# RWKV-style mixing layer with token pooling, decode rows and squared-ReLU MLP

A Trainium2 kernel in Tile, and a series of changes to it. Each change is traced through the code, then its result is given.

The kernel takes 1,024 prompt tokens and 8 decode tokens as `xT`, in four column blocks (`SEG`) and two halves (`HALF`). `token_block` splits each scaled block into a high and a low F32R part and computes its inverse norm `rs`. `project` multiplies the parts with split weights in PSUM, and its `use` callback scales the result by `rs`. `ORDER` fixes the order in which projections (R), per-unit preparation (S), inverses (I), state chains (C), pooling (P), the later tokens (T) and the second low-rank pass (L) are coded; the output projection, the residual in `x1` and the MLP follow. Tile generates all waits from the recorded reads and writes, and tiles of one tag take that tag's slots in the order of their first writes.

## The inputs

The reference program's inputs, by name, type and shape:

~~~text
x_prompt: float32 [1, 1024, 1024]
x_sample: float32 [8, 1, 1024]
state_wkv: float32 [1, 8, 8, 64, 64]
state_shift: float32 [1, 8, 1, 1792]
state_pool: float32 [1, 8, 15, 512]
norm1_g: float32 [1, 1024]
w_in: float32 [1, 1024, 2304]
shift_mu: float32 [1, 1792]
pool_w: float32 [1, 4, 128, 128]
pool_scale: float32 [1, 512]
w0: float32 [1, 512]
w_lora_up: float32 [1, 64, 512]
a0: float32 [1, 512]
a_lora_up: float32 [1, 64, 512]
g_lora_up: float32 [1, 128, 512]
k_k: float32 [1, 512]
k_a: float32 [1, 512]
r_k: float32 [1, 8, 64]
ln_x_g: float32 [1, 512]
ln_x_b: float32 [1, 512]
w_out: float32 [1, 1024, 1024]
norm2_g: float32 [1, 1024]
w_up: float32 [1, 1024, 4096]
w_down: float32 [1, 4096, 1024]
norm_f_g: float32 [1024]
~~~

## The kernel

This version passes the check below. Parts that the changes do not touch are left out, as marked.

~~~python
from contextlib import ExitStack
import numpy as np
import concourse.bass as bass
from concourse import mybir
F32 = mybir.dt.float32
F32R = mybir.dt.float32r
AF = mybir.ActivationFunctionType
ALU = mybir.AluOpType
AX = mybir.AxisListType
PSUM = bass.MemoryType.PSUM
DRAM = bass.MemoryType.DRAM
P = 128
D = 1024
NP = 1024
NDEC = 8
T = NP + NDEC
BLK = [(0, 512), (512, 260), (772, 260)]
SEG = [(0, 256), (256, 256), (512, 256), (768, 264)]
HALF = [(0, 512), (512, 520)]
KT = D // P
NJ = 14
BIG = 1.0e38
LEAD = 600
LEADX = 300
LEADS = 1000
LEADW = 0
LEADE = 200
LEADI = 500
LEADJ = 500
NMA = 4
NRKV = 2
NWR = 4
NWH = 6
NX = 2
QUEUE = 1
ORDER = """R0 S0 R1 S1 P00 I0 Q P01 C0 I1 P02 C1 R2 S2 R3 T S3 L I2 R4 C2 I3 R5 C3 S4 S5 I4 R6 C4 I5 R7 C5 S6 S7 I6 P10 C6 I7 P11 P12 D"""
NBV = 4
NSEG = 4
V_G1, V_MU, V_PS, V_A0, V_KK, V_KA, V_RK, V_LG, V_LB, V_G2, V_GF, V_W0 = 0, 8, 22, 26, 30, 34, 38, 42, 46, 50, 58, 66
NVEC = 70
C_ID, C_MS, C_BO, C_CJ, C_ON, C_D = 0, 128, 256, 384, 512, 640
C_RC = C_D + 520
NCONST = C_RC + 64
def shape_constants():
    c = np.zeros((P, NCONST), np.float32)
    p = np.arange(P)
    s = p % 64
    c[:, C_ID:C_ID + 128] = np.eye(P)
    t = np.arange(64)
    c[:, C_MS:C_MS + 64] = s[:, None] < t[None, :]
    c[:, C_MS + 64:C_MS + 128] = s[:, None] <= t[None, :]
    same = (p[:, None] // 64) == (p[None, :] // 64)
# ... lines 53 to 56 left out
    for g, w in enumerate((2, 4, 8, 16)):
        c[:, C_RC + 16 * g:C_RC + 16 * g + 16] = 1.0 / np.minimum(w, np.arange(16) + 1)
    return c
class Unit:
    def __init__(self, hp, half):
        self.hp, self.half = hp, half
        self.nm = f"{hp}_{half}"
class Block:
    def __init__(self, n):
        self.q, self.b = n // 2 % 2, n % 2 + 2 * (n // 4)
        self.nm = f"{self.q}_{self.b}"
        self.U, self.AR, self.RB, self.BKT = {}, {}, {}, {}
def build(nc, tc, I, O, dbg=None):
    with ExitStack() as ctx:
        _build(ctx, nc, tc, I, O, dbg or {})
def _build(ctx, nc, tc, I, O, dbg):
    V, A, PE, SY, GP = nc.vector, nc.scalar, nc.tensor, nc.sync, nc.gpsimd
    def f32(ap):
        return ap.bitcast(F32)
    def act(out, in_, func=AF.Copy, bias=0.0, scale=1.0, **k):
        A.activation(out, in_, func, bias=bias, scale=scale, **k)
    def open_pool(stack, name, bufs=1, **k):
        return stack.enter_context(tc.tile_pool(name=name, bufs=bufs, **k))
    R = (slice(0, 64), slice(64, 128))
    QM = (A, GP, SY)[QUEUE]
    A.preload_act_table_set("natural_log_exp_and_others")
    cp = open_pool(ctx, "const")
    wp = open_pool(ctx, "weights")
    ps_d = open_pool(ctx, "psd", 2, space=PSUM)
    ps_m = open_pool(ctx, "psm", 2, space=PSUM)
    dr = open_pool(ctx, "scratch", space=DRAM)
    mix_d = [[dr.tile([P, HALF[i][1]], F32, name=f"mix{k}_{i}") for i in range(2)] for k in range(KT)]
    cst = cp.tile([P, NCONST], F32, name="cst")
    vec = cp.tile([P, NVEC], F32, name="vec")
    SY.dma_start(vec, I["vecs"])
    ident = cst[:, C_ID:C_ID + 128]
    MS = cst[:, C_MS:C_MS + 128]
    BO = cst[:, C_BO:C_BO + 128]
    CJ = cst[:, C_CJ:C_CJ + 128]
    ON = cst[:, C_ON:C_ON + 128]
    DM = cst[:, C_D:C_D + 520]
    col = lambda base, i: vec[:, base + i:base + i + 1]
    sm = cp.tile([P, 4], F32, name="sm")
    for i, v in enumerate((1e-6, 1e-12, 64e-5, -0.5)):
        V.memset(sm[:, i:i + 1], v)
    EPS6, EPS12, EPSG, MHALF = (sm[:, i:i + 1] for i in range(4))
    ona = cp.tile([P, 26], F32, name="ona")
# ... lines 104 to 108 left out
    def rstd(out, ps, ms, tmp):
        act(ms, ps, AF.Identity, bias=EPS6, scale=1.0 / D)
        act(tmp, ms, AF.Ln)
        act(out, tmp, AF.Exp, scale=-0.5)
        V.tensor_tensor(tmp, out, out, op=ALU.mult)
        V.scalar_tensor_tensor(tmp, tmp, -0.5, ms, ALU.mult, ALU.mult)
        V.scalar_tensor_tensor(out, tmp, 1.5, out, ALU.add, ALU.mult)
    def sigm(out, in_, bias, scale, last_bias=0.0):
        act(out, in_, AF.Exp, bias=bias, scale=scale)
        V.tensor_scalar(out, out, BIG, None, ALU.min)
        act(out, out, AF.Ln, bias=1.0)
        act(out, out, AF.Exp, scale=-1.0, bias=last_bias)
    def weights(src, into=None):
        out = []
        n = int(np.prod(src.shape[1:]))
        for o in range(0, n, 512):
            w = min(512, n - o)
            raw = wp.tile([P, 512], F32, tag="wr", name="wr", bufs=NWR)
            if len(src.shape) > 2:
                GP.dma_start(raw.rearrange("p (m c) -> p m c", c=P), src)
            else:
                GP.dma_start(raw[:, :w], src[:, o:o + w])
            if into:
                h, l = into
            else:
                h = wp.tile([P, 512], F32R, tag="wh", name="wh", bufs=NWH)
                l = wp.tile([P, 512], F32R, tag="wl", name="wl", bufs=NWH)
            with tc.high_priority(offset=LEADW):
                act(h[:, :w], raw[:, :w])
                V.tensor_tensor(l[:, :w], raw[:, :w], f32(h[:, :w]), op=ALU.subtract)
            out += [(h[:, c:c + P], l[:, c:c + P]) for c in range(0, w, P)]
        return out
    def gemm(ps, w, ops):
        n = 3 * len(ops)
        i = 0
        for (h, l), (mh, ml) in zip(w, ops):
            for lhs, rhs in ((h, mh), (h, ml), (l, mh)):
                PE.matmul(ps, lhs, rhs, start=i == 0, stop=i == n - 1)
                i += 1
    st_left, st_x, st_s = ExitStack(), ExitStack(), ExitStack()
    zp = open_pool(st_left, "zp", reuse_waits="tile")
    rcp = open_pool(st_left, "rcp", reuse_waits="tile")
    ps_c = open_pool(st_left, "psc", 1, space=PSUM)
    pcs = ps_c.tile([P, 512], F32, name="pcs")
    ps_i = open_pool(st_left, "psi", 1, space=PSUM)
    ps_y = open_pool(st_left, "psy", 2, space=PSUM)
    s1 = open_pool(st_s, "s1", reuse_waits="tile")
    pp = open_pool(st_x, "pp", side="right", reuse_waits="tile")
    xp = open_pool(st_x, "xp", side="right", reuse_waits="tile")
    big = lambda nm, t="u0": pp.tile([P, 536], F32, tag="p" + t, name=nm)
    X = {}
    def token_block(b):
        c0, n = SEG[b]
        xh = xp.tile([P, KT, 264], F32R, tag="xh", name=f"xh{b}", bufs=NX)
        xl = xp.tile([P, KT, 264], F32R, tag="xl", name=f"xl{b}", bufs=NX)
        rs = xp.tile([P, 264], F32, tag="rs", name=f"rs{b}", bufs=NX)
        X[b] = (xh, xl, rs)
        acc = big(f"acc{b}", "f" if b % 2 else "e")[:, :512].rearrange("p (k t) -> p k t", k=2)
        raw = []
        def parts(k):
            if b == 0:
                xr = big(f"xr{b}_{k}", ("u0", "u1", "d0", "d1")[k // 2])
            elif b == 1:
                xr = s1.tile([P, 512 if k > 2 else 520], F32, tag=("w", "a", "t", "kk")[k // 2], name=f"xr{b}_{k}")
            else:
                xr = wp.tile([P, 512], F32, tag="wr", name=f"xr{b}_{k}", bufs=NWR)
            xr = xr[:, :512].rearrange("p (k t) -> p k t", k=2)
            raw.append(xr)
            SY.dma_start(xr, I["xT"][:, k:k + 2, c0:c0 + 256])
            for i in range(2):
                x, g, h = xr[:, i, :], col(V_G1, k + i), xh[:, k + i, :256]
                act(h, x, scale=g)
                V.scalar_tensor_tensor(xl[:, k + i, :256], x, g, f32(h), ALU.mult, ALU.subtract)
        def square(k):
            xr = raw[k // 2]
            if k:
                act(xr, xr, AF.Square)
                V.tensor_tensor(acc, acc, xr, op=ALU.add)
            else:
                act(acc, xr, AF.Square)
        for k in range(0, KT, 2):
            parts(k)
            if b > 1:
                square(k)
            if b == 0 and k == 2:
                yield
        yield
        if b < 2:
            for k in range(0, KT, 2):
                square(k)
        ss = (ps_i if b < 2 else ps_d).tile([P, 512], F32, tag="i" if b < 2 else "d", name=f"ss{b}")
        for i in range(2):
            PE.matmul(ss[:, :256], ON, acc[:, i, :], start=i == 0, stop=i == 1)
        if b == 3:
            xd, xg = (s1.tile([P, KT, NDEC], F32, tag=x, name=f"xd{x}") for x in ("t", "kk"))
            SY.dma_start(xd, I["xT"][:, :, NP:])
            V.tensor_tensor(xg, xd, vec[:, V_G1:V_G1 + 8].unsqueeze(2).to_broadcast([P, KT, NDEC]), op=ALU.mult)
            act(xh[:, :, 256:264], xg)
            V.tensor_tensor(xl[:, :, 256:264], xg, f32(xh[:, :, 256:264]), op=ALU.subtract)
            V.tensor_tensor(xg, xd, xd, op=ALU.mult)
            V.tensor_reduce(xd[:, 0, :], xg.rearrange("p k b -> p b k"), axis=AX.X, op=ALU.add)
            PE.matmul(ss[:, 256:264], ON, xd[:, 0, :], start=True, stop=True)
        ms, t = (s1.tile([P, 264], F32, tag="pr", name=f"{x}{b}", bufs=3) for x in ("ms", "tt"))
        with tc.high_priority(offset=LEADX if b > 1 else 0):
            rstd(rs[:, :n], ss[:, :n], ms[:, :n], t[:, :n])
        yield
    def project_block(m, w, b, use):
        n = SEG[b][1]
        first = m == 17 and b < 2
        ps = (ps_y if first else ps_d).tile([P, 512], F32, tag="y" if first else "d", name=f"pj{m}_{b}")
        gemm(ps[:, :n], w, [(X[b][0][:, k, :n], X[b][1][:, k, :n]) for k in range(KT)])
        with tc.high_priority(offset=LEADE):
            use(b, n, ps, X[b][2])
    ahead, late = {}, {}
    def project(m, half, use):
        w = ahead.pop(m, None) or weights(I["w_in"][m])
        for b in (2 * half, 2 * half + 1):
            if b in late:
                with tc.high_priority(offset=LEADX):
                    next(late.pop(b))
            project_block(m, w, b, use)
    tailU = zp.tile([P, 4, 23], F32, name="tailU")
    tailS = zp.tile([P, NJ, 9], F32, name="tailS")
    prevT = zp.tile([P, NJ, NDEC], F32, name="prevT")
    carry = zp.tile([P, NJ], F32, name="carry")
    def shifted(j, half, out):
        mu = col(V_MU, j)
        def use(b, n, ps, rs):
            l0 = 256 * (b % 2)
            pr = s1.tile([P, 264], F32, tag="pr", name=f"pr{j}_{b}", bufs=3)
            V.tensor_tensor(pr[:, :n], ps[:, :n], rs[:, :n], op=ALU.mult)
            act(out[:, l0:l0 + n], pr[:, :n], scale=omu[:, j:j + 1])
            d = out[:, l0 + 1:l0 + 256]
            V.scalar_tensor_tensor(d, pr[:, 0:255], mu, d, ALU.mult, ALU.add)
            if b:
                d = out[:, l0:l0 + 1]
                V.scalar_tensor_tensor(d, carry[:, j:j + 1], mu, d, ALU.mult, ALU.add)
            if b < 3:
                act(carry[:, j:j + 1], pr[:, 255:256])
            else:
                d = out[:, l0 + 256:l0 + 264]
                V.scalar_tensor_tensor(d, prevT[:, j, :], mu, d, ALU.mult, ALU.add)
                act(tailS[:, j, :], pr[:, 255:264])
        project(4 + j, half, use)
    wup, aup, lol = (zp.tile([P, 512], F32R, name=x) for x in ("wup", "aup", "lol"))
    glu = zp.tile([P, 512], F32, name="glu")
    Zt = {}
    def low_rank(half):
        n = HALF[half][1]
        z0 = big(f"z0{half}", "f")
        zw, za = (zp.tile([P, 520], F32R, tag=x, name=f"{x}{half}") for x in ("zw", "za"))
        z1 = zp.tile([P, 520], F32, tag="z1", name=f"z1{half}", bufs=2)
        shifted(12, half, z0)
        shifted(13, half, z1)
        sigm(z0[0:64, :n], z0[0:64, :n], 0.0, 2.0)
        V.tensor_scalar(z0[0:64, :n], z0[0:64, :n], -2.0, 1.0, ALU.mult, ALU.add)
        for z, r, q in ((zw, R[0], R[1]), (za, R[1], R[0])):
            act(z[r, :n], z0[r, :n])
            V.tensor_tensor(z[q, :n], z0[r, :n], f32(z[r, :n]), op=ALU.subtract)
        sigm(z1[:, :n], z1[:, :n], 0.0, -1.0)
        Zt[half] = (zw, za, z1)
    def lora_up(ps, w, hp, z, r, cs):
        hcol = slice(hp * P, (hp + 1) * P)
        PE.matmul(ps, w[:, hcol], z[:, cs], start=True, stop=False)
        PE.matmul(ps, lol[r, hcol], z[r, cs], start=False, stop=True)
    dvec = zp.tile([P, 4, 5, NDEC], F32, name="dvec")
    rocol = zp.tile([P, 4, NDEC], F32, name="rocol")
    def rkv(U):
        U.k, U.r, U.v = (s1.tile([P, 520], F32, tag=x, name=f"{x}{U.nm}", bufs=NRKV) for x in "krv")
        for t, base in ((U.k, 4), (U.r, 0), (U.v, 8)):
            shifted(base + U.hp, U.half, t)
    Sf = [zp.tile([P, 2, 64], F32, name=f"Sf{q}") for q in range(2)]
    blocks = [Block(n) for n in range(8)]
    def stage1(U):
# ... lines 283 to 285 left out
        tmp = lambda x, w=512: s1.tile([P, w], F32, tag=x, name=f"{x}{nm}")
        psm = lambda x: ps_m.tile([P, 512], F32, tag="m", name=f"{x}{nm}")
# ... lines 288 to 301 left out
        t, kk = tmp("t"), tmp("kk")
        act(t, k, AF.Square, scale=col(V_KK, hp))
        pk = psm("pk")
        PE.matmul(pk, BO, t, start=True, stop=True)
        act(t, pk, AF.Ln, bias=EPS12)
        act(t, t, AF.Exp, scale=-0.5)
        V.scalar_tensor_tensor(kk, k, col(V_KK, hp), t, ALU.mult, ALU.mult)
        V.scalar_tensor_tensor(t, kk, -1.0, a[:, :512], ALU.mult, ALU.mult)
        act(a[:, :512], a[:, :512], AF.Identity, bias=oka[:, hp:hp + 1], scale=col(V_KA, hp))
        V.tensor_tensor(k, k, a[:, :512], op=ALU.mult)
        U.bv = rcp.tile([P, 512], F32, tag="bv", name=f"bv{nm}", bufs=NBV)
        V.scalar_tensor_tensor(U.bv, r, col(V_RK, hp), k, ALU.mult, ALU.mult)
        pb = psm("pb")
        PE.matmul(pb, BO, U.bv, start=True, stop=True)
# ... lines 316 to 319 left out
        for i in range(2):
# ... lines 321 to 323 left out
            B = blocks[2 * pair + i]
            B.U[u] = U
            if u == 0:
                B.AA = rcp.tile([P, 8 * 64 + 16], F32, tag="AA", name=f"AA{B.nm}", bufs=2)
                GP.memset(B.AA[:, 512:], 0.0)
                B.gam = rcp.tile([P, 2, 4], F32, tag="gam", name=f"gam{B.nm}", bufs=4)
            act(B.gam[:, u], Ep[:, cc, 64])
            A3 = B.AA[:, 256 * u:256 * u + 256].rearrange("p (c t) -> p c t", t=64)
            seg = u + 2 * i if pair % 2 else 2 * u + i
            AR, RB, BKT = B.AR[u], B.RB[u], B.BKT[u] = ARs[seg], RBs[seg], BKTs[seg]
            for h in range(2):
# ... lines 335 to 339 left out
            scs = [ps_m.tile([P, 4, 128], F32, tag="m", name=f"sc{nm}_{h}") for h in range(2)]
# ... lines 341 to 351 left out
            pt = ps_m.tile([P, 4, 128], F32, tag="m", name=f"bkt{nm}")
# ... lines 353 to 358 left out
    def token_rows(B):
        i = B.b % 2
        B.SV = rcp.tile([P, 4, 2, 2, 64], F32, tag="SV", name=f"SV{B.nm}", bufs=2)
        S2 = B.SV.rearrange("p (c e) u h t -> p c e u h t", e=2)
        pv = ps_m.tile([P, 2, 2, 128], F32, tag="m", name=f"vt{B.nm}")
        for u in range(2):
            for c in range(2):
                PE.transpose(pv[:, c, u, :], B.U[u].v[:, 256 * i + 128 * c:256 * i + 128 * c + 128], ident)
        for h in range(2):
            for e in range(2):
                act(S2[R[1 - h], :, e, :, h, :], pv[R[e], :, :, 64 * h:64 * h + 64])
    ARs = [rcp.tile([P, 4, 2, 2, 64], F32, name=f"AR{i}") for i in range(NSEG)]
    RBs = [rcp.tile([P, 4, 2, 64], F32, name=f"RB{i}") for i in range(NSEG)]
    BKTs = [rcp.tile([P, 4, 2, 64], F32, name=f"BKT{i}") for i in range(NSEG)]
    BK = rcp.tile([P, 4, 2, 64], F32, name="BK")
# ... lines 374 to 376 left out
    Xs = rcp.tile([64, 272], F32, name="Xs")
    Es = rcp.tile([64, 16, 48], F32, name="Es")
    TTs = [rcp.tile([P, 8, 2, 64], F32, name=f"TT{i}") for i in range(2)]
    blk_d = [dr.tile([32 * 2080], F32, name=f"blk{i}") for i in range(2)]
    inv_d = [dr.tile([8, 4, 32, 64], F32, name=f"inv{i}") for i in range(2)]
    parity = [0]
    def inverse_setup():
        V.memset(Xs, 0.0)
        for t in range(16):
            V.memset(Xs[:, 17 * t:17 * t + 1], 1.0)
        V.memset(Es, 0.0)
        for t in TTs:
            V.memset(t, 0.0)
        for d in inv_d:
            SY.dma_start(d[:, :, 16:32, 32:64].rearrange("c g i k -> (c g) i k"), Es[0:32, :, 0:32])
    def inverse(B):
# ... lines 393 to 395 left out
        AA = B.AA[:, 0:512].rearrange("p (c t) -> p c t", t=64)
        Dg = rcp.tile([64, 272], F32, tag="Dg", name=f"Dg{B.nm}")
        tm = rcp.tile([64, 512], F32, tag="tm", name=f"tm{B.nm}")
        tw = rcp.tile([64, 64], F32, tag="tw", name=f"tw{B.nm}")
# ... lines 400 to 405 left out
        with tc.high_priority(offset=LEADI):
            m = 1
            while m < 16:
                nb = 8 // m
                def quarter(x, r, c):
                    o = 16 * m * r + m * c
                    x = x.rearrange("p (b q) -> p b q", b=nb)[:, :, o:o + 16 * m]
                    return x.rearrange("p b (i c) -> p b i c", c=16)[:, :, :, 0:m]
                L, X21 = quarter(Dg, 0, 1), quarter(Xs, 1, 0)
                if m == 1:
                    V.tensor_copy(X21, L)
                else:
                    W = tw[:, :8 * m].rearrange("p (b i j) -> p b i j", b=nb, i=m)
# ... lines 419 to 434 left out
            X = Xs[:, 0:256].rearrange("p (t s) -> p t s", s=16)
            XT = X.rearrange("p t s -> p s t")
# ... lines 437 to 444 left out
            TX = rcp.tile([P, 8, 64], F32, tag="TX", name=f"TX{B.nm}")
            SY.dma_start(TX, inv.rearrange("c g r k -> (g r) c k"))
        with tc.high_priority(offset=LEADJ):
            pi = ps_i.tile([P, 512], F32, tag="i", name=f"pi{B.nm}")
# ... lines 449 to 455 left out
            Z = rcp.tile([P, 8, 16], F32, tag="Z", name=f"Z{B.nm}")
# ... lines 457 to 464 left out
            XB = rcp.tile([P, 8, 32], F32, tag="Dg", name=f"XB{B.nm}")
            V.transpose(XB, TX[:, :, 0:32])
            Z2 = rcp.tile([P, 8, 32], F32, tag="tm", name=f"Z2{B.nm}")
            RQ = [(slice(64 * h, 64 * h + 32), slice(64 * h + 32, 64 * h + 64)) for h in range(2)]
# ... lines 469 to 482 left out
    def chain(B):
        i, half = B.b % 2, B.b // 2
        SV, TT, Sq = B.SV, B.TT, Sf[B.q]
        for h in range(2):
            if B.b == 0:
                GP.memset(SV[R[h], 0, :, h, :], 0.0)
            else:
                act(SV[R[h], 0, :, h, :], Sq[R[h]])
        pyp = [ps_y.tile([P, 512], F32, tag="y", name=f"py{B.nm}_{u}") for u in range(2)]
# ... lines 492 to 494 left out
        for c in range(4):
            gn = f"{B.nm}_{c}"
            gam = [B.gam[:, u, c:c + 1] for u in range(2)]
            sg = rcp.tile([P, 2, 2, 64], F32, tag="sg", name=f"sg{gn}", bufs=2)
# ... lines 499 to 501 left out
            Q = rcp.tile([P, 2, 2, 64], F32, tag="Q", name=f"Q{gn}", bufs=1)
# ... lines 503 to 513 left out
            for h in range(2):
                for u in range(2):
                    dst = Sq[R[h], u, :] if c == 3 else SV[R[h], c + 1, u, h, :]
                    V.scalar_tensor_tensor(dst, pu[R[h], u, h, :], gam[u][R[h]], sg[R[h], u, h, :], ALU.mult, ALU.add)
        ys, q = (rcp.tile([P, 2, 256], F32, tag=x, name=f"{x}{B.nm}") for x in ("ys", "q"))
# ... lines 519 to 533 left out
        for u in range(2):
            hp = 2 * B.q + u
            out = ys[:, u]
            V.scalar_tensor_tensor(out, out, col(V_LG, hp), B.U[u].bv[:, ts], ALU.mult, ALU.add)
            V.scalar_tensor_tensor(out, out, col(V_LB, hp), pm[:, 256 * u:256 * u + 256], ALU.add, ALU.mult)
            QM.dma_start(mix_d[4 + hp][half][:, ts], out)
            if B.b == 3:
                QM.dma_start(O["wkv_p"][hp], Sq[:, u, :])
    def decode(dp):
# ... lines 543 to 546 left out
        da, dq, dk, dw, dy = (dp.tile([P, 4, 8], F32, tag=x, name=x) for x in ("da", "dq", "dk", "dw", "dy"))
        r2 = dp.tile([P, 4, 8, 2], F32, tag="r2", name="r2")
        i2 = dp.tile([P, 64], F32, tag="i2", name="i2")
# ... lines 550 to 553 left out
        S = []
        for hp in range(4):
            S.append(dp.tile([P, 8, 64], F32, tag="S", name=f"dS{hp}", bufs=2))
            SY.dma_start(S[hp], I["state_wkvT"][:, hp])
        pt, pw = (ps_m.tile([P, 512], F32, tag="m", name=x) for x in ("pad", "pwd"))
# ... lines 559 to 585 left out
        for hp in range(4):
            q5 = lambda q: dvec[:, hp, q, :]
            W, X2, T2 = (dp.tile([P, 8, 64], F32, tag=x, name=f"{x}{hp}") for x in ("dW", "dX", "dT"))
            pa, pv = (ps_m.tile([P, 512], F32, tag="m", name=f"{x}{hp}") for x in ("dpa", "dpv"))
# ... lines 590 to 598 left out
            V.tensor_tensor(T2, p3(pa), bc(q5(1)), op=ALU.mult)
            V.tensor_tensor(S[hp], S[hp], T2, op=ALU.subtract)
            V.tensor_tensor(W, p3(pv), bc(q5(2)), op=ALU.mult)
            V.tensor_tensor(S[hp], S[hp], W, op=ALU.add)
# ... lines 603 to 608 left out
        pt = ps_m.tile([P, 512], F32, tag="m", name="ydT")
# ... lines 610 to 624 left out
    poold = zp.tile([P, 4, NDEC], F32, name="poold")
    ucar = zp.tile([P, 4, 16], F32, name="ucar")
    def pool_rows():
        sp = big("sp")
        SY.dma_start(sp[:, :480], I["state_poolT"])
        for g, win in enumerate((2, 4, 8, 16)):
            V.tensor_reduce(poold[:, g, :], sp[:, 120 * g:120 * g + 120].rearrange("p (b r) -> p b r", r=15)[:, :, 16 - win:15],
                            axis=AX.X, op=ALU.add)
        QM.dma_start(O["pool_s"], I["state_pool"][:, 1:15, :])
    def pool_group(g, half):
        win = 2 << g
        u, d = big(f"u{g}_{half}", f"u{g % 2}"), big(f"d{g}_{half}", f"d{g % 2}")
        e = d if g == 0 else big(f"e{g}_{half}", "e")
        if half:
            act(u[:, 0:16], ucar[:, g, :])
        else:
            GP.memset(u[:, 0:16], 0.0)
        def use(b, n, ps, rs):
            l0 = 16 + 256 * (b % 2)
            V.tensor_tensor(u[:, l0:l0 + n], ps[:, :n], rs[:, :n], op=ALU.mult)
        w = weights(I["w_in"][g])
        for i in range(2):
            project_block(g, w, 2 * half + i, use)
            yield
        n = HALF[half][1]
        pw_sb = pp.tile([P, P], F32, tag="pw", name=f"pw{g}_{half}")
        GP.dma_start(pw_sb, I["pool_w"][g])
        if half:
            act(tailU[:, g, :], u[:, 16 + 497:16 + 520])
        else:
            act(ucar[:, g, :], u[:, 512:528])
        src, w, i, o = u, 1, g % 2, 1
# ... lines 657 to 662 left out
        if half:
            V.tensor_tensor(poold[:, g, :], poold[:, g, :], u[:, 528:536], op=ALU.add)
            V.scalar_tensor_tensor(d[:, 528:536], poold[:, g, :], 1.0 / win, u[:, 528:536], ALU.mult, ALU.subtract)
        else:
            V.tensor_tensor(d[:, 16:32], d[:, 16:32], cst[:, C_RC + 16 * g:C_RC + 16 * g + 16], op=ALU.mult)
            V.tensor_tensor(d[:, 16:32], d[:, 16:32], u[:, 16:32], op=ALU.subtract)
            c = 32
        V.scalar_tensor_tensor(d[:, c:528], d[:, c:528], 1.0 / win, u[:, c:528], ALU.mult, ALU.subtract)
        yield
        for o, w in ((0, 256), (256, n - 256)):
            ps = ps_m.tile([P, 512], F32, tag="m", name=f"po{g}_{half}_{o}")
            PE.matmul(ps[:, :w], pw_sb, d[:, 16 + o:16 + o + w], start=True, stop=True)
            act(d[:, 16 + o:16 + o + w], ps[:, :w], scale=col(V_PS, g))
        QM.dma_start(mix_d[g][half], d[:, 16:16 + n])
    groups = {}
    def pools(half, part):
        if part == 0:
            groups[half] = [pool_group(g, half) for g in range(4)]
        for g in ((0, 1, 0, 1, 0, 1), (2, 3, 2, 3, 0, 1, 2, 3), (2, 3))[part]:
            next(groups[half][g], None)
    def tails():
        QM.dma_start(O["tailU"], tailU)
        QM.dma_start(O["tailS"], tailS)
    units = [Unit(n % 4, n // 4) for n in range(8)]
    starts = [token_block(b) for b in range(2)]
    ahead[16] = weights(I["w_in"][16, :, 0:512])
    next(starts[0])
    ahead[16] += weights(I["w_in"][16, :, 512:])
    for t in starts:
        next(t)
    ahead[17] = weights(I["w_in"][17])
    SY.dma_start(cst, I["consts"])
    for t in starts:
        next(t)
    SY.dma_start(prevT, I["state_shiftT"])
    for w, r, src in ((wup, R[0], "w_lora_up"), (aup, R[1], "a_lora_up")):
        raw = wp.tile([P, 512], F32, tag="wr", name=f"r{src}", bufs=NWR)
        for q in R:
            SY.dma_start(raw[q], I[src])
        act(w, raw)
        V.tensor_tensor(lol[r], raw[r], f32(w[r]), op=ALU.subtract)
    SY.dma_start(glu, I["g_lora_up"])
    inverse_setup()
    low_rank(0)
    def lead_chain(B):
        with tc.high_priority(offset=LEAD):
            chain(B)
    def later_tokens():
        with tc.high_priority(offset=LEADX):
            late.update((b, token_block(b)) for b in (2, 3))
            next(late[2])
            ahead[16] = weights(I["w_in"][16])
            next(late[3])
    st_d = ExitStack()
    dec = []
    def decode_start():
        st_s.close()
        dec.append(decode(open_pool(st_d, "dp", reuse_waits="tile")))
        next(dec[0])
    calls = {"R": (rkv, units), "S": (stage1, units), "I": (inverse, blocks), "C": (lead_chain, blocks)}
    for c in ORDER.split():
        if c[0] in calls:
            call, of = calls[c[0]]
            call(of[int(c[1])])
        elif c[0] == "P":
            pools(int(c[1]), int(c[2]))
        else:
            {"Q": pool_rows, "T": later_tokens, "L": lambda: low_rank(1), "D": decode_start}[c]()
    dec = dec[0]
    tails()
    st_x.close()
    x1 = []
    def open_x1(half):
        c0, n = HALF[half]
        xq = open_pool(ctx, f"x1{half}", side="right", reuse_waits="tile")
        x1.append(xq.tile([P, KT, n], F32, name=f"x1{half}"))
        for k in range(0, KT, 4):
            SY.dma_start(x1[half][:, k:k + 4, :], I["xT"][:, k:k + 4, c0:c0 + n])
    def x1s(m, c, n):
        h = int(c >= 512)
        return x1[h][:, m, c - 512 * h:c - 512 * h + n]
    def mixed(op, k, half, bufs):
        n = HALF[half][1]
        raw = op.tile([P, n], F32, tag="mr", name=f"mr{k}_{half}", bufs=bufs)
        h = op.tile([P, n], F32R, tag="mh", name=f"mh{k}_{half}", bufs=8)
        l = op.tile([P, n], F32R, tag="ml", name=f"ml{k}_{half}", bufs=8)
        SY.dma_start(raw, mix_d[k][half])
        act(h, raw)
        V.tensor_tensor(l, raw, f32(h), op=ALU.subtract)
        return h, l
    def out_block(m, w, ops, half, o, q):
        c = HALF[half][0] + o
        ps = ps_d.tile([P, 512], F32, tag="d", name=f"mx{half}_{m}_{o}_{len(ops)}")
        gemm(ps[:, :q], w, [(h[:, o:o + q], l[:, o:o + q]) for h, l in ops])
        d = x1s(m, c, q)
        V.tensor_tensor(d, ps[:, :q], d, op=ALU.add)
    lead_chain(blocks[7])
    open_x1(0)
    with tc.tile_pool(name="opa", bufs=1, side="right", reuse_waits="tile") as op:
        ops = [mixed(op, k, 0, NMA) for k in range(KT)]
        for m in range(KT):
            out_block(m, weights(I["w_out"][m]), ops, 0, 0, 512)
            next(dec, None)
    open_x1(1)
    for _ in dec:
        pass
    st_d.close()
    st_left.close()
    hq = open_pool(ctx, "h2", reuse_waits="tile")
    h2 = [hq.tile([P, KT, T], F32R, tag=f"h2{x}", name=f"h2{x}") for x in "hl"]
    rs2 = hq.tile([P, T], F32, name="rs2")
    def square_sum(ps, m, c, n, acc, sq):
        act(sq if m else acc, x1s(m, c, n), AF.Square)
        if m:
            V.tensor_tensor(acc, acc, sq, op=ALU.add)
        if m == KT - 1:
            PE.matmul(ps[:, :n], ON, acc, start=True, stop=True)
    def norm2(c, n, tmp):
        for m in range(KT):
            x, h, g = x1s(m, c, n), h2[0][:, m, c:c + n], col(V_G2, m)
            act(h, x, scale=g)
            V.scalar_tensor_tensor(h2[1][:, m, c:c + n], x, g, f32(h), ALU.mult, ALU.subtract)
        ss = ps_m.tile([P, 512], F32, tag="m", name=f"ss2{c}")
        acc = tmp(f"acc2{c}")[:, :n]
        for m in range(KT):
            square_sum(ss, m, c, n, acc, m and tmp(f"sq2_{c}_{m}")[:, :n])
        rstd(rs2[:, c:c + n], ss[:, :n], tmp(f"ms2{c}")[:, :n], tmp(f"tt2{c}")[:, :n])
    ups = {}
    def up(f, w, b):
        if f not in ups:
            ups[f] = [mp.tile([P, T], F32R, tag=f"u{x}", name=f"u{x}{f}", bufs=6) for x in "hl"]
        uh, ul = ups[f]
        c, n = BLK[b]
        cs = slice(c, c + n)
        ps = ps_u.tile([P, 512], F32, tag="u", name=f"up{f}_{c}")
        gemm(ps[:, :n], w, [(h2[0][:, k, cs], h2[1][:, k, cs]) for k in range(KT)])
        u = tmp(f"u{f}_{c}")[:, :n]
        V.scalar_tensor_tensor(u, ps[:, :n], 0.0, rs2[:, cs], ALU.max, ALU.mult)
        V.tensor_tensor(u, u, u, op=ALU.mult)
        act(uh[:, cs], u)
        V.tensor_tensor(ul[:, cs], u, f32(uh[:, cs]), op=ALU.subtract)
    ps_u = open_pool(ctx, "psu", 4, space=PSUM)
    with tc.tile_pool(name="opb", bufs=1, reuse_waits="tile") as op:
        ops = [mixed(op, k, 1, 3) for k in range(KT - 1)]
        for m in range(KT):
            w = weights(I["w_out"][m, :, :(KT - 1) * P])
            for o in (0, 260):
                out_block(m, w, ops, 1, o, 260)
        norm2(0, 512, lambda x: op.tile([P, 512], F32, tag="n2", name=x, bufs=2))
        last = [mixed(op, KT - 1, 1, 3)]
        w7 = [w for m in (0, 4) for w in weights(I["w_out"][m:m + 4, :, (KT - 1) * P:].rearrange("m p c -> p m c"))]
        for m in range(KT):
            for o in (0, 260):
                out_block(m, w7[m:m + 1], last, 1, o, 260)
    mp = open_pool(ctx, "mlp", reuse_waits="tile")
    tmp = lambda x, t="u": mp.tile([P, 512], F32, tag=t, name=x, bufs=3 if t == "u" else 1)
    w = weights(I["w_up"][0])
    up(0, w, 0)
    for c, n in BLK[1:]:
        norm2(c, n, tmp)
    for b in (1, 2):
        up(0, w, b)
    def ups_of(f):
        w = weights(I["w_up"][f])
        for b in range(3):
            up(f, w, b)
    def down(g, m, b, w):
        c, n = BLK[b]
        ps = ps_d.tile([P, 512], F32, tag="d", name=f"dn{g}_{m}_{b}")
        gemm(ps[:, :n], w, [(ups[4 * g + j][0][:, c:c + n], ups[4 * g + j][1][:, c:c + n]) for j in range(4)])
        d = x1s(m, c, n)
        V.tensor_tensor(d, ps[:, :n], d, op=ALU.add)
    for f in range(1, 4):
        ups_of(f)
    for g in range(7):
        ups_of(4 * g + 4)
        for m in range(KT):
            w = weights(I["w_down"][g, m])
            for b in range(3):
                down(g, m, b, w)
        for f in range(4 * g + 5, 4 * g + 8):
            ups_of(f)
    w7 = [hq.tile([P, 8, 512], F32R, tag=f"h2{x}", name=f"w7{x}") for x in "hl"]
    ws = [weights(I["w_down"][7, m], None if m < 4 else [x[:, m, :] for x in w7]) for m in range(KT)]
    pending = []
    def final(b, m, rs):
        c, n = BLK[b]
        h = int(b > 0)
        d = x1s(m, c, n)
        V.scalar_tensor_tensor(d, d, col(V_GF, m), rs, ALU.mult, ALU.mult)
        k = 2 if b == 2 else 4
        if m % k == k - 1:
            o = c - 512 * h
            (A if m == 3 else SY).dma_start(O["yT"][:, m + 1 - k:m + 1, c:c + n], x1[h][:, m + 1 - k:m + 1, o:o + n])
    for b, (c, n) in enumerate(BLK):
        ss = ps_u.tile([P, 512], F32, tag="u", name=f"ss3{b}")
        acc = tmp(f"acc3{c}", "acc")[:, :n]
        for m in range(KT):
            down(7, m, b, ws[m])
            d = x1s(m, c, n)
            sq = tmp(f"sq3_{b}_{m}")[:, :n] if m else acc
            act(sq, d, AF.Square)
            if 0 < m < KT - 1:
                V.tensor_tensor(acc, acc, sq, op=ALU.add)
            if m > KT - 3:
                PE.matmul(ss[:, :n], ON, acc if m < KT - 1 else sq, start=m < KT - 1, stop=m == KT - 1)
            if pending and (b == 2 or m > 2):
                final(*pending.pop(0))
        if b == 2:
            for q in pending:
                final(*q)
            pending = []
        rs = mp.tile([P, 512], F32, tag="rs3", name=f"rs3{b}", bufs=2)[:, :n]
        rstd(rs, ss[:, :n], tmp(f"ms3{b}")[:, :n], tmp(f"tt3{b}")[:, :n])
        pending += [(b, m, rs) for m in range(KT)]
    for q in pending:
        final(*q)
OUTS = {
# ... lines 881 to 883 left out
def layout(inp):
# ... lines 885 to 887 left out
    A = {}
# ... lines 889 to 891 left out
    A["vecs"] = np.concatenate([cols(n) for n in ("norm1_g", "shift_mu", "pool_scale", "a0", "k_k", "k_a", "r_k",
                                                  "ln_x_g", "ln_x_b", "norm2_g", "norm_f_g", "w0")], axis=1)
    A["w_in"] = tiles(g("w_in")[0]).reshape(18, P, D)
    A["w_out"] = tiles(g("w_out")[0]).reshape(8, P, D)
    A["w_up"] = tiles(g("w_up")[0]).reshape(32, P, D)
# ... lines 897 to 904 left out
    A["pool_w"] = g("pool_w")[0]
    return {k: np.ascontiguousarray(v) for k, v in A.items()}
def program(A, dbg=()):
    import concourse.bacc as bacc
    import concourse.tile as tile
    nc = bacc.Bacc("TRN2", target_bir_lowering=False, num_devices=1)
    I = {n: nc.dram_tensor(f"in_{n}", a.shape, F32, kind="ExternalInput").ap() for n, a in A.items()}
    O = {n: nc.dram_tensor(f"out_{n}", s, F32, kind="ExternalOutput").ap() for n, s in OUTS.items()}
    G = {n: nc.dram_tensor(f"dbg_{n}", s, F32, kind="ExternalOutput").ap() for n, s in dbg}
    with tile.TileContext(nc) as tc:
        build(nc, tc, I, O, G)
    return nc
def kernel(**inputs):
    from concourse.bass_utils import run_bass_kernel_spmd as run
    A = layout(inputs)
    nc = program(A)
    r = run(nc, [{f"in_{n}": a for n, a in A.items()}], core_ids=[0]).results[0]
    return outputs({n: r[f"out_{n}"] for n in OUTS})
def outputs(o):
    y = o["yT"].transpose(2, 1, 0).reshape(T, D)
    rows = lambda t: t.transpose(2, 1, 0).reshape(t.shape[2], -1)
    shift, pool = rows(o["tailS"]), rows(o["tailU"])
    return (
        y[:NP].reshape(1, NP, D), y[NP:].reshape(NDEC, 1, D),
        o["wkv_p"].reshape(1, 1, 8, 64, 64).transpose(0, 1, 2, 4, 3),
        shift[0].reshape(1, 1, 1, NJ * P), pool[:15].reshape(1, 1, 15, 512),
        o["wkv_s"].reshape(2, 64, 4, NDEC, 64).transpose(3, 2, 0, 4, 1).reshape(1, NDEC, 8, 64, 64), shift[1:].reshape(1, 8, 1, NJ * P),
        np.concatenate([o["pool_s"], pool[15:, None]], axis=1)[None],
    )
~~~

## The check

Each version is built for the chip and then run in the instruction-level simulator with its race detector on. The run must end, and the outputs must be finite and agree with the reference within bounds. A version can fail by a data race (a PSUM bank conflict among them), a semaphore race, a deadlock, NaN or inf, wrong values, a read of memory that it has not written, or a refusal by the build. The simulator fills memory that was never written with NaN and refuses most reads of bytes that still belong to an earlier tile. Tile gives a tile its slot at its first write; tiles of one tag take their slots in the order in which the code first writes them, while other ready work may be reordered; a deadlock over slots is found when the kernel is built.

## Change 1, to the kernel above

~~~diff
--- before.py
+++ after.py
@@ -209,7 +209,7 @@
             V.tensor_reduce(xd[:, 0, :], xg.rearrange("p k b -> p b k"), axis=AX.X, op=ALU.add)
             PE.matmul(ss[:, 256:264], ON, xd[:, 0, :], start=True, stop=True)
         ms, t = (s1.tile([P, 264], F32, tag="pr", name=f"{x}{b}", bufs=3) for x in ("ms", "tt"))
-        with tc.high_priority(offset=LEADX if b > 1 else 0):
+        with tc.high_priority(offset=LEADX if b == 2 else 0):
             rstd(rs[:, :n], ss[:, :n], ms[:, :n], t[:, :n])
         yield
     def project_block(m, w, b, use):
@@ -220,7 +220,19 @@
         with tc.high_priority(offset=LEADE):
             use(b, n, ps, X[b][2])
     ahead, late = {}, {}
+    def project_later():
+        ws = [ahead.pop(m) for m in (16, 17)]
+        for b in (2, 3):
+            next(late.pop(b))
+            if b == 2:
+                next(late[3])
+            for w, (m, use) in zip(ws, hold):
+                project_block(m, w, b, use)
+    hold = []
     def project(m, half, use):
+        if m > 15 and half:
+            hold.append((m, use))
+            return
         w = ahead.pop(m, None) or weights(I["w_in"][m])
         for b in (2 * half, 2 * half + 1):
             if b in late:
@@ -260,6 +272,8 @@
         z1 = zp.tile([P, 520], F32, tag="z1", name=f"z1{half}", bufs=2)
         shifted(12, half, z0)
         shifted(13, half, z1)
+        if half:
+            project_later()
         sigm(z0[0:64, :n], z0[0:64, :n], 0.0, 2.0)
         V.tensor_scalar(z0[0:64, :n], z0[0:64, :n], -2.0, 1.0, ALU.mult, ALU.add)
         for z, r, q in ((zw, R[0], R[1]), (za, R[1], R[0])):
@@ -712,7 +726,7 @@
             late.update((b, token_block(b)) for b in (2, 3))
             next(late[2])
             ahead[16] = weights(I["w_in"][16])
-            next(late[3])
+            ahead[17] = weights(I["w_in"][17])
     st_d = ExitStack()
     dec = []
     def decode_start():
@@ -733,9 +747,11 @@
     st_x.close()
     x1 = []
     def open_x1(half):
-        c0, n = HALF[half]
+        n = HALF[half][1]
         xq = open_pool(ctx, f"x1{half}", side="right", reuse_waits="tile")
         x1.append(xq.tile([P, KT, n], F32, name=f"x1{half}"))
+    def load_x1(half):
+        c0, n = HALF[half]
         for k in range(0, KT, 4):
             SY.dma_start(x1[half][:, k:k + 4, :], I["xT"][:, k:k + 4, c0:c0 + n])
     def x1s(m, c, n):
@@ -760,6 +776,7 @@
     open_x1(0)
     with tc.tile_pool(name="opa", bufs=1, side="right", reuse_waits="tile") as op:
         ops = [mixed(op, k, 0, NMA) for k in range(KT)]
+        load_x1(0)
         for m in range(KT):
             out_block(m, weights(I["w_out"][m]), ops, 0, 0, 512)
             next(dec, None)
@@ -804,6 +821,7 @@
     ps_u = open_pool(ctx, "psu", 4, space=PSUM)
     with tc.tile_pool(name="opb", bufs=1, reuse_waits="tile") as op:
         ops = [mixed(op, k, 1, 3) for k in range(KT - 1)]
+        load_x1(1)
         for m in range(KT):
             w = weights(I["w_out"][m, :, :(KT - 1) * P])
             for o in (0, 260):
~~~

The change runs second-half projections 16 and 17 block by block in project_later, prefetches ahead[17], limits rstd's raised priority to block 2, and loads x1 through load_x1 after mixed. Two things are to be checked: whether acc3 and z01 can each take and release the one slot of tag pf, and whether load_x1 fills x1[half] before out_block reads it.

`next(late[3])` is coded directly after block 2's `next(late.pop(b))`. acc3's first write, the Square of xr3_0, thus precedes `project_block` 16 for block 2, whose `act(out[:, l0:l0 + n], ...)` first writes z01. Tag pf passes from z00 to acc3 to z01. z01 waits for the two ss3 matmuls that read acc3, coded after block 2's projections. Besides acc3, they need a slot of tag d for ss3: the order is ss2, pj16_2, pj17_2, ss3 on two slots, and pj16_2 is released by the multiply into pr12_2. That multiply needs rs2 and the third pr slot beside ms2 and tt2. None of this reads z01, so acc3 is released, z01 is written, and block 3 completes it.

`load_x1(0)` stands before the first `out_block` of half 0. Its two DMAs write 8 × 512 columns, and each half-0 add waits for the one that wrote its columns. `load_x1(1)` likewise writes 8 × 520 columns from 512 on, ahead of the adds at `o` = 0 and 260. x11's load waits for the opa tiles whose bytes it takes.

Verdict: it passes the check.

Result: the version passed the check.

## Change 2, on top of change 1

~~~diff
--- before.py
+++ after.py
@@ -223,9 +223,10 @@
     def project_later():
         ws = [ahead.pop(m) for m in (16, 17)]
         for b in (2, 3):
+            if b == 3:
+                with tc.high_priority(offset=LEADX):
+                    next(late[3])
             next(late.pop(b))
-            if b == 2:
-                next(late[3])
             for w, (m, use) in zip(ws, hold):
                 project_block(m, w, b, use)
     hold = []
~~~

The change moves the first step of late[3] from after block 2's rstd to the start of block 3's turn in project_later, at raised priority. Two things are to be checked: whether rs3 is written before project_block's use reads it for block 3, and whether z01 and acc3 take the one slot of tag pf in an order that lets each be released.

Block 3's turn runs `next(late[3])`, then `next(late.pop(b))`, whose `rstd` writes rs3, and only then `project_block` 16 and 17. In the code, rs3 is written before the `use` that multiplies by it. That write needs ss3, whose columns 0:256 come from two matmuls that read acc3.

Tag pf has one slot. In block 2's turn `project_block` 16 writes z01[:, 0:256], and acc3's first write, the Square of xr3_0, is coded after it. The slot goes to z01 first; raised priority does not alter the order within a tag. acc3 must wait until z01's last access: block 3's columns, the `sigm` call on `z0` and the copies to zw and za.

Block 3's columns of z01 need pr12_3, which needs rs3, which needs ss3, which needs acc3. acc3 waits for z01 and z01 for acc3. xr3_0 to xr3_6 meanwhile keep all `NWR` = 4 slots of tag wr, since each is last read by a write to acc3, so later `weights` calls stop too. The build finds the deadlock.

Verdict: it deadlocks.

Result: the version deadlocked.

~~~text
DeadlockException: Deadlock detected!
Tile u2_1_5849 (needed by I-5852, InstActivation from kernel.py::77) is waiting for a slot of tag 'pu0' of pool 'pp' (bufs=1); all of that tag's slots are held by u0_1_5444.
Tile pw1_1_5586 (needed by I-5587, InstDMACopy from kernel.py::666) is waiting for a slot of tag 'pw' of pool 'pp' (bufs=1); all of that tag's slots are held by pw0_1_5579.
Tile u3_1_5891 (needed by I-5894, InstActivation from kernel.py::77) is waiting for a slot of tag 'pu1' of pool 'pp' (bufs=1); all of that tag's slots are held by u1_1_5485.
Tile wr_3057 (needed by I-3058, InstDMACopy from kernel.py::130) is waiting for a slot of tag 'wr' (without tag= or offset=, a tile's tag is its name) of pool 'weights' (bufs=4); all of that tag's slots are held by xr3_0_2779, xr3_2_2786, xr3_4_2794, xr3_6_2802.
[cut]
~~~

## Change 3, on top of change 1

~~~diff
--- before.py
+++ after.py
@@ -223,9 +223,9 @@
     def project_later():
         ws = [ahead.pop(m) for m in (16, 17)]
         for b in (2, 3):
-            next(late.pop(b))
-            if b == 2:
-                next(late[3])
+            with tc.high_priority(offset=LEADX):
+                for _ in late.pop(b):
+                    pass
             for w, (m, use) in zip(ws, hold):
                 project_block(m, w, b, use)
     hold = []
~~~

The change makes project_later run each late generator to its end at raised priority just before that block's projections. Two things are to be checked: whether acc3 can obtain the slot of tag pf in its order with z01, and whether xh3, xl3 and rs3 are complete before project_block reads them.

Each turn of `project_later` now exhausts its own generator. late[2] had its first step in `later_tokens`, so block 2 gets ss2 and rs2, and then `project_block` 16 writes z01[:, 0:256]. late[3] has not started; its first step, with acc3's first write, is coded after that. Tag pf has one slot and serves tiles in the order of their first writes, so z01 takes it and acc3 queues behind, whatever the priority.

z01 is released after its last access in `low_rank(1)`, which includes block 3's columns 256 to 519. Those come from pr12_3 = pj16_3 × rs3, and rs3 comes from ss3, whose first two matmuls read acc3. acc3 waits for z01, z01 for rs3, and rs3 for acc3.

xh3 and xl3 come from the raw tiles and from xd, without acc3, so they can be completed; rs3 cannot. The four xr3 tiles stay in the four wr slots, because their last readers write acc3, so later `weights` calls wait as well. The build stops on this circle.

Verdict: it deadlocks.

Result: the version deadlocked.

~~~text
DeadlockException: Deadlock detected!
Tile u2_1_5849 (needed by I-5852, InstActivation from kernel.py::77) is waiting for a slot of tag 'pu0' of pool 'pp' (bufs=1); all of that tag's slots are held by u0_1_5444.
Tile pw1_1_5586 (needed by I-5587, InstDMACopy from kernel.py::665) is waiting for a slot of tag 'pw' of pool 'pp' (bufs=1); all of that tag's slots are held by pw0_1_5579.
Tile u3_1_5891 (needed by I-5894, InstActivation from kernel.py::77) is waiting for a slot of tag 'pu1' of pool 'pp' (bufs=1); all of that tag's slots are held by u1_1_5485.
Tile wr_3057 (needed by I-3058, InstDMACopy from kernel.py::130) is waiting for a slot of tag 'wr' (without tag= or offset=, a tile's tag is its name) of pool 'weights' (bufs=4); all of that tag's slots are held by xr3_0_2779, xr3_2_2786, xr3_4_2794, xr3_6_2802.
[cut]
~~~

## Change 4, to the kernel above

~~~diff
--- before.py
+++ after.py
@@ -159,10 +159,13 @@
     X = {}
     def token_block(b):
         c0, n = SEG[b]
-        xh = xp.tile([P, KT, 264], F32R, tag="xh", name=f"xh{b}", bufs=NX)
-        xl = xp.tile([P, KT, 264], F32R, tag="xl", name=f"xl{b}", bufs=NX)
-        rs = xp.tile([P, 264], F32, tag="rs", name=f"rs{b}", bufs=NX)
+        xh = xp.tile([P, KT, 266], F32R, tag="xh", name=f"xh{b}", bufs=NX)
+        xl = xp.tile([P, KT, 266], F32R, tag="xl", name=f"xl{b}", bufs=NX)
+        rs = xp.tile([P, 266], F32, tag="rs", name=f"rs{b}", bufs=NX)
         X[b] = (xh, xl, rs)
+        if b:
+            for t, q in zip(X[b][:2], X[b - 1]):
+                act(t[:, :, 0:2], f32(q[:, :, 256:258]))
         acc = big(f"acc{b}", "f" if b % 2 else "e")[:, :512].rearrange("p (k t) -> p k t", k=2)
         raw = []
         def parts(k):
@@ -176,9 +179,9 @@
             raw.append(xr)
             SY.dma_start(xr, I["xT"][:, k:k + 2, c0:c0 + 256])
             for i in range(2):
-                x, g, h = xr[:, i, :], col(V_G1, k + i), xh[:, k + i, :256]
+                x, g, h = xr[:, i, :], col(V_G1, k + i), xh[:, k + i, 2:258]
                 act(h, x, scale=g)
-                V.scalar_tensor_tensor(xl[:, k + i, :256], x, g, f32(h), ALU.mult, ALU.subtract)
+                V.scalar_tensor_tensor(xl[:, k + i, 2:258], x, g, f32(h), ALU.mult, ALU.subtract)
         def square(k):
             xr = raw[k // 2]
             if k:
~~~

The change widens xh, xl and rs to 266 columns, copies two columns from the preceding block to the front, and stores the tokens from column 2. Two things are to be checked: whether each column that project_block reads through :n is written and matches the same column of rs, and whether the b == 3 writes at 256:264 leave that block's tokens intact.

`project_block` still reads `X[b][0][:, k, :n]`, columns 0 to 255 for block 0, while `parts` writes columns 2 to 257. The copy into `0:2` stands under `if b:`, so block 0 skips it, and columns 0 and 1 of xh0 and xl0 are never written in any of the eight k-slices. Their first reader is `low_rank(0)`: `shifted(12, 0, z0)` calls `project(16, ...)`, and the first matmul of `gemm` for block 0 takes `xh0[:, 0, :256]` as its moving operand. Two of its 256 columns are unwritten NaN; a chip would multiply leftover bytes.

The pairing with rs is also broken. rs column t comes from the squares of the block's token t, but xh column t holds token t − 2, so the multiply in `use` scales by another token's norm. That gives wrong values, after the matmul has read.

For b == 3, `act(xh[:, :, 256:264], xg)` overwrites columns 256 and 257, which hold that block's last two prompt tokens. That write is coded after T, so block 0's matmul is met first.

Verdict: it reads memory that it has not written, or goes out of bounds.

Result: the version read memory that it had not written, or went out of bounds.

~~~text
RuntimeError: Attempt to read data for sbuf tensor xh0_173 (id: 44) accessed memory that's partially uninitialized
~~~
